# A change to a kernel

A Trainium2 kernel in raw Bass. Each change is traced through the code before it is run; then its result is given, and at the end why.

## The inputs

From the reference program:

~~~python
D_MODEL = 1024
BATCH = 1
SEQ = 512
DEPTH = 2
DEC_BATCH = 8
DEC_SEQ = 4
PAST_LEN = 256
PAGE_SIZE = 128
N_EVEN = (DEPTH + 1) // 2
N_ODD = DEPTH // 2
RET_HEADS = 4
RET_DK = 128
RET_DV = 128
RET_CHUNK = 128
RET_THETA = 10000.0
SG_GROUPS = 4
SG_CH = 128
SG_CHUNK = 128
RET_W = RET_HEADS * RET_DK
SG_W = SG_GROUPS * SG_CH
EVEN_IN = 4 * RET_W + 2 * SG_W
EVEN_OUT = RET_HEADS * RET_DV + SG_W
NSA_HEADS = 16
NSA_KV = 4
HEAD_DIM = D_MODEL // NSA_HEADS
NSA_REP = NSA_HEADS // NSA_KV
NSA_Q_W = NSA_HEADS * HEAD_DIM
NSA_KV_W = 6 * NSA_KV * HEAD_DIM
ODD_IN = NSA_Q_W + NSA_KV_W + 3 * NSA_HEADS
CMP_LEN = 32
CMP_STRIDE = 16
SEL_BLK = 64
SEL_TOPK = 16
SEL_QBLK = 64
WINDOW = 512
WIN_BLK = 128
ROPE_DIM = HEAD_DIM // 4
ROPE_THETA = 500000.0
ATTN_SCALE = HEAD_DIM ** -0.5
D_FF = ((8 * D_MODEL // 3 + 127) // 128) * 128
CONV_W = 3
EPS = 1e-6
NEG = -1e30
FORCE = 1e9
kernel_name = 'retnet_gmlp_nsa_convffn_hybrid_step'
~~~

The reference program's inputs, by name, type and shape:

~~~text
x_prompt: float32 [1, 512, 1024]
x_sample: float32 [8, 4, 1024]
state_ret: float32 [1, 8, 4, 128, 128]
cache_cmp: float32 [1, 20, 128, 2, 4, 64]
cache_sel: float32 [1, 20, 128, 2, 4, 64]
state_win: float32 [1, 8, 256, 2, 4, 64]
state_ffn: float32 [2, 8, 2, 5632]
page_table: int32 [8, 2]
norm_mix_pre: float32 [2, 1024]
norm_mix_post: float32 [2, 1024]
norm_ffn_pre: float32 [2, 1024]
norm_ffn_post: float32 [2, 1024]
e_w_in: float32 [1, 1024, 3072]
e_w_out: float32 [1, 1024, 1024]
e_sg_ln_g: float32 [1, 512]
e_sg_ln_b: float32 [1, 512]
e_sg_w: float32 [1, 4, 128, 128]
e_sg_b: float32 [1, 4, 128]
o_w_in: float32 [1, 1024, 2608]
o_w_out: float32 [1, 1024, 1024]
o_pe_k: float32 [1, 32, 64]
o_pe_v: float32 [1, 32, 64]
o_phi_k: float32 [1, 32, 64, 64]
o_phi_v: float32 [1, 32, 64, 64]
f_w_in: float32 [2, 1024, 5632]
f_conv_w: float32 [2, 3, 5632]
f_conv_b: float32 [2, 5632]
f_w_out: float32 [2, 2816, 1024]
~~~

## The kernel

This version passes the check below. Parts that the changes do not touch are left out, as marked.

~~~python
from contextlib import ExitStack
import numpy as np
import concourse.bass as bass
from concourse import mybir
F32 = mybir.dt.float32
F32R = mybir.dt.float32r
ALU = mybir.AluOpType
ACT = mybir.ActivationFunctionType
AX_X = mybir.AxisListType.X
P = 128
D = 1024
DC = D // P
SEQ, DB, DS = 512, 8, 4
NS = DB * DS
T = NS + SEQ
TH = T // 2
TQ = T // 4
NT = 1 + SEQ // P
RH, DK = 4, 128
# ... lines 20 to 22 left out
PAST, PAGE = 256, 128
NPG = PAST // PAGE
KS = PAST + DS
# ... lines 26 to 31 stand in the diff
BIG = 3e38
UNIT = 2048
THETA_E = 1.0 / (10000.0 ** np.linspace(0.0, 1.0, DK // 2))
# ... lines 35 to 38 left out
def shape_constants():
    pos = np.concatenate([np.tile(PAST + np.arange(DS), DB), np.arange(SEQ)]).astype(np.float64)
# ... lines 41 to 67 left out
    c["same_s"] = same.astype(np.float64)
    c["row_of_s"] = (np.arange(DS)[:, None] == (s % DS)[None, :]).astype(np.float64)
# ... lines 70 to 113 left out
class Order:
    def __init__(self, eng, chain):
        self.eng, self.chain, self.count, self.last = eng, chain, {}, None
    def __call__(self, ins, sem=None):
        sem = self.chain if sem is None else sem
# ... lines 119 to 121 left out
    def wait(self):
        self.eng.wait_ge(*self.last)
def build_program(nc, a, o):
    with ExitStack() as ctx:
        sems = {}
        def sem(name):
            if name not in sems:
                sems[name] = ctx.enter_context(nc.semaphore(name))
            return sems[name]
        place = {"at": 16512}
        def sb(name, shape, dt=F32, at=None):
            size = int(np.prod(shape[1:])) * 4
            size = (size + 31) // 32 * 32
            off = place["at"] if at is None else at
            assert off + size <= nc.sbuf_usable_end, (name, off, size)
            t = nc.alloc_sbuf_tensor_at(name, shape, dt, offset=off)
            if at is None:
                place["at"] = off + size
            return t
# ... lines 141 to 149 left out
        kcs = sb("kcs", [P, DB, 2, NCS])
        vcs = sb("vcs", [2 * NCS, DB, P])
        pe_bias = sb("pe_bias", [P, 2])
        rq, rr = sb("rq", [P, TQ]), sb("rr", [P, TQ])
        R0 = place["at"]
        y = sb("y", [P, DC, T])
        aH, aL = sb("aH", [P, FH, T], F32R), sb("aL", [P, FH, T], F32R)
# ... lines 157 to 160 left out
        gated = sb("gated", [P, T])
# ... lines 162 to 165 left out
        sqf = [conv[:, 0, 0:T], conv[:, 1, 0:T]]
        sqm_t = sb("sqm", [P, 2, T], at=R0 + DC * T * 4)
        sqm = [sqm_t[:, 0, :], sqm_t[:, 1, :]]
        end_ffn = place["at"]
        place["at"] = R0
        qT, kT = sb("qT", [P, RH, T]), sb("kT", [P, RH, T])
        vN, svn = sb("vN", [P, NT, 512]), sb("svn", [P, NT, 512])
        silu_g, uT = sb("silu_g", [P, RH, T]), sb("uT", [P, RH, T])
        kN, qd, st = sb("kN", [P, RH, P]), sb("qd", [P, RH, P]), sb("st", [P, RH, P])
        decay, inner = sb("decay_sb", [P, RH, P]), sb("inner", [P, RH, P])
        sgb, wmT, sgw = sb("sgb", [P, 4, P]), sb("wmT", [P, 4, P]), sb("sgw", [P, 4, P])
        wmS = sb("wmS", [NS, 4, NS])
        cosE, sinE, swp = sb("cosE", [P, T]), sb("sinE", [P, T]), sb("swp", [P, T])
        qdec, qdecs = sb("qdec", [P, RH, P]), sb("qdecs", [P, RH, NS])
        kdec, batch_of = sb("kdec", [P, 8]), sb("batch_of_sb", [NS, DB])
        decs, same_s, row_of_s = sb("decs", [NS, RH, NS]), sb("same_sb", [NS, NS]), sb("row_sb", [4, NS])
        lng, lnb, lnt = sb("lng", [P, 512]), sb("lnb", [P, 512]), sb("lnt", [P, 512])
        tril = sb("tril", [P, P])
        lns = sb("lns", [P, 4, NT * 4])
        vB = sb("vB", [NS, DB, P])
        s0 = sb("s0", [P, DB, 2, P])
        place["at"] = R0
# ... lines 188 to 197 stand in the diff
        kcP, vcP, vcPt = sb("kcP", [P, 2, NCP]), sb("vcP", [NCP, 2, P]), sb("vcPt", [P, 2, NCP])
        qS = sb("qS", [P, DB, 2, 32])
        O1 = place["at"]
        phiK2, phiV2 = sb("phiK2", [P, CL, P]), sb("phiV2", [P, CL, P])
        cPT = sb("cPT", [P, 4, SEQ])
        place["at"] = O1
# ... lines 204 to 210 left out
        place["at"] = O1
        rowsb = sb("rowsb", [P, 2, 2, NPG, 512], at=R0)
        newb = sb("newb", [DS, 2, 2, 512])
        kTs = sb("kTs", [P, 2, 2, KS])
        mask_s, pair_of = sb("mask_s_sb", [P, KS]), sb("pair_of_sb", [P, 2, NCS])
        sms, prs, pTs = sb("sms", [P, 2, KS]), sb("prs", [P, 2, KS]), sb("pTs", [P, 2, 3, P])
        css, csm, cpb = sb("css", [P, DB, NCS]), sb("csm", [P, DB]), sb("cpb", [P, DB, 2, NCS])
        cpTs = sb("cpTs", [2 * NCS, DB, P])
# ... lines 219 to 223 left out
        yout = sb("yout", [P, NT, D], at=R0 + DC * T * 4 + 64)
        gemm = [ctx.enter_context(nc.psum_tensor(f"gemm{n}", [P, 2, 512], F32)) for n in range(2)]
        misc = ctx.enter_context(nc.psum_tensor("misc", [P, 4, 512], F32))
        b4, b5, b6, b7 = (misc[:, n, :] for n in range(4))
# ... lines 228 to 230 left out
        def by4(ap):
            return ap.rearrange("p (a b) -> p a b", a=4)
# ... lines 233 to 239 left out
        root_ready, rec_ready, rstd_ready = sem("root_ready"), sem("rec_ready"), sem("rstd_ready")
        x_ready, y_scaled = sem("x_ready"), sem("y_scaled")
        pe_c, act_c, dve_c, pool_c = sem("pe_chain"), sem("act_chain"), sem("dve_chain"), sem("pool_chain")
        loads = sem("first_loads")
# ... lines 244 to 251 stand in the diff
        ln_var, ln_root, svn_ready = sem("ln_var"), sem("ln_root"), sem("svn_ready")
        swapped, roped = sem("swapped"), sem("roped")
        k_turned, k_ready, in_done, in_ready, qd_ready = sem("k_turned"), sem("k_ready"), sem("in_done"), sem("in_ready"), sem("qd_ready")
# ... lines 255 to 282 left out
        RS = misc[:, 1:3, 0:TH]
        N_BAR = 4
        block = ctx.enter_context(nc.Block())
        def meet(eng, order, n):
            order(eng.drain(), phase)
            eng.wait_ge(phase, N_BAR * (n + 1))
# ... lines 289 to 295 left out
        def unit_source(u):
# ... lines 297 to 301 left out
            elif kind == "odd_in":
# ... lines 303 to 305 left out
            elif kind == "ffn_in":
# ... lines 307 to 323 left out
        for u in range(len(UNITS)):
            total[u % 2] += 16 * (2 if UNITS[u][0] == "ffn_in" else 1)
            landed.append(total[u % 2])
# ... lines 327 to 332 stand in the diff
                    sp.dma_start(dst, src).then_inc(raw_ready[u % 2], 16)
        @block.tensor
        def _(pe):
            order = Order(pe, pe_c)
            def turn(out, in_, sem_=None, k=P, base=0):
                ins = pe.transpose(out, in_, ident[base:base + k, base:base + k])
                if sem_ is not None:
                    order(ins, sem_)
                return ins
# ... lines 342 to 344 left out
            def feature_chunk(u, j, nk, xh, xl, fill=None):
# ... lines 346 to 348 left out
                for k in range(nk):
                    if fill is not None:
                        pe.wait_ge(h_ready, DC * fill + k + 1)
                    at = k * width + (j * P if width == 256 else 0)
                    wh, wl = wH[:, u % 2, at:at + P], wL[:, u % 2, at:at + P]
                    for part, (w, x) in enumerate(((wh, xh), (wh, xl), (wl, xh))):
                        for n in range(2):
                            ins = pe.matmul(gemm[c % 2][:, n, 0:TH], w, x[:, k, n * TH:(n + 1) * TH],
                                            start=(k == 0 and part == 0), stop=(k == nk - 1 and part == 2))
                order(ins, gemm_done)
            def token_chunk(u, t, width=256, fill=None):
# ... lines 360 to 362 left out
                for k in range(DC):
# ... lines 364 to 367 left out
                    for part, (x, w) in enumerate(((xh, wh), (xh, wl), (xl, wh))):
                        ins = pe.matmul(gemm[c % 2][:, 0, 0:width], x, w,
# ... lines 370 to 373 left out
            def square_sum(n, m, sq):
                pe.wait_ge(sq_ready, DC * n + m + 1)
                if m == 0 and n:
                    pe.wait_ge(root_ready, n)
                for q in range(4):
                    ins = pe.matmul(b4[32 * q:32 * q + 32, 0:TQ], mean_d[:, :], sq[m % 2][:, q * TQ:(q + 1) * TQ],
                                    start=(m == 0), stop=(m == DC - 1))
                order(ins, sq_used)
            def spread_rstd(n):
                pe.wait_ge(rec_ready, n + 1)
                for q in range(4):
                    ins = pe.matmul(misc[:, 1 + q // 2, (q % 2) * TQ:(q % 2 + 1) * TQ], spread[:, q, :], rr[:, :],
                                    start=True, stop=True)
                order(ins, rstd_ready)
            pe.wait_ge(loads, LOADS)
            pe.wait_ge(consts, 3)
            for dc in range(DC):
                if dc >= 2:
                    pe.wait_ge(xt_ready, dc - 1)
                for t in range(4):
                    turn(misc[:, dc % 2, t * P:(t + 1) * P], xin[:, t + 1, dc * P:(dc + 1) * P])
# ... lines 395 to 437 stand in the diff
                lo, hi = chunk_cols(c)
                pe.wait_ge(roped, 8)
                if c:
                    pe.wait_ge(k_ready, c)
                for h in range(RH):
                    turn(b4[:, h * P:(h + 1) * P], kT[:, h, lo:hi], k_turned if h == RH - 1 else None)
                if c:
                    pe.wait_ge(in_ready, c)
                for h in range(RH):
                    ins = pe.matmul(b5[:, h * P:(h + 1) * P], kT[:, h, lo:hi], qT[:, h, lo:hi], start=True, stop=True)
# ... lines 448 to 460 left out
                for h in range(RH):
                    ins = pe.matmul(b7[:, h * P:(h + 1) * P], kN[:, h, :], vN[:, c + 1, h * P:(h + 1) * P], start=True, stop=True)
                order(ins, st_done)
            def retention_sample():
                pe.wait_ge(k_ready, 4)
                for h in range(RH):
                    turn(b4[0:NS, h * P:(h + 1) * P], kT[:, h, 0:NS], k_turned if h == RH - 1 else None)
                pe.wait_ge(in_ready, 4)
                for h in range(RH):
                    ins = pe.matmul(b5[0:NS, h * NS:(h + 1) * NS], kT[:, h, 0:NS], qT[:, h, 0:NS], start=True, stop=True)
# ... lines 471 to 476 left out
                for h in range(RH):
# ... lines 478 to 487 left out
                    if h:
                        pe.wait_ge(s0_ready, h)
# ... lines 490 to 505 stand in the diff
                if UNITS[u][3] == 5:
                    for t in range(NT):
                        token_chunk(u, t)
# ... lines 509 to 514 stand in the diff
                    retention(n - 8)
            retention_sample()
            pe.wait_ge(s0_ready, RH)
            pe.wait_ge(o_ev, 5)
            for h in range(RH):
                pe.wait_ge(hsq, h + 1)
                for n in range(2):
                    ins = pe.matmul(misc[32 * h:32 * h + 32, n, 0:TH], mean_k[:, :], swp[:, n * TH:(n + 1) * TH],
# ... lines 523 to 525 left out
            for h in range(RH):
                if h:
                    pe.wait_ge(ret_ready, h)
                for n in range(2):
                    ins = pe.matmul(misc[:, 2 + n, 0:TH], spread[:, h, :], kT[:, 1, n * TH:(n + 1) * TH], start=True, stop=True)
                order(ins, hspread)
            pe.wait_ge(svn_ready, 1)
            for c in range(NT):
                if c >= 2:
                    pe.wait_ge(mix_ready, c - 1)
                for g in range(4):
                    if c == 0:
                        ins = pe.matmul(misc[:, 0, g * NS:(g + 1) * NS], svn[0:NS, 0, g * P:(g + 1) * P], wmS[:, g, :], start=True, stop=True)
                    else:
                        ins = pe.matmul(misc[:, c % 2, g * P:(g + 1) * P], svn[:, c, g * P:(g + 1) * P], wmT[:, g, :], start=True, stop=True)
                order(ins, mixed)
            meet(pe, order, 1)
            def project_out(first, fill, n):
                for i in range(4):
                    unit(first + i)
                    for j in range(2):
                        feature_chunk(first + i, j, DC, hH, hL, fill if i == j == 0 else None)
                        if 2 * i + j:
                            square_sum(n, 2 * i + j - 1, sqm)
                square_sum(n, DC - 1, sqm)
                spread_rstd(n)
# ... lines 552 to 746 left out
            for m in finish_turn:
                pe.wait_ge(x_ready, DC * (FINAL_POST + 1))
                for half in range(2):
# ... lines 750 to 753 left out
                    for z, t in enumerate(tiles):
                        w = NS if t == 0 else P
                        turn(misc[0:w, n % 2, z * P:(z + 1) * P],
                             xT[:, m, tile_start(t):tile_start(t) + w], out_turned if z == len(tiles) - 1 else None)
        @block.scalar
        def _(act):
            order = Order(act, act_c)
            def activate(out, in_, func, sem_=None, **kw):
                order(act.activation(out, in_, func, **kw), sem_)
            def split_hi(u):
# ... lines 764 to 768 left out
                activate(unit_view(wH, u), unit_view(raw, u), ACT.Copy, hi_ready)
# ... lines 770 to 773 left out
            def root(n):
# ... lines 775 to 777 left out
                activate(rq[:, :], b4[:, 0:TQ], ACT.Sqrt, root_ready, bias=eps[:, 0:1])
            def fill_hi(fill, k, src):
                if k == 0 and fill:
                    act.wait_ge(gemm_done, FIRST_CHUNK[FILL_AFTER[fill]])
                activate(hH[:, k, :], src, ACT.Copy, h_hi)
            def norm_fill(pf, fill):
                for k in range(DC):
                    act.wait_ge(ht_ready, DC * pf + k + 1)
                    fill_hi(fill, k, y[:, k, :])
            def chunk_ready(c):
                act.wait_ge(gemm_done, c + 1)
                return gemm[c % 2]
            split_hi(0)
# ... lines 791 to 822 stand in the diff
                what = UNITS[u][2]
                for j in range(UNITS[u][3]):
                    c = FIRST_CHUNK[u] + j
                    if what < 4:
# ... lines 827 to 830 left out
                        activate(halves(swp[0:64, :]), ps[64:128, :, 0:TH], ACT.Copy)
                        activate(halves(swp[64:128, :]), ps[0:64, :, 0:TH], ACT.Copy, swapped)
                    elif what in (6, 7):
                        activate(halves(silu_g[:, 2 * (what - 6) + j, :]), chunk_ready(c)[:, :, 0:TH], ACT.Silu, evacuated[c % 2])
                    elif what in (8, 9):
                        activate(halves(uT[:, 2 * (what - 8) + j, :]), chunk_ready(c)[:, :, 0:TH], ACT.Copy, evacuated[c % 2])
                if n == 1:
                    act.wait_ge(ln_var, 1)
                    activate(lns[:, 2, :], lns[:, 1, :], ACT.Sqrt, ln_root, bias=eps[:, 0:1], scale=1.0 / P)
# ... lines 840 to 846 left out
            activate(halves(kT[:, 0, :]), misc[:, 0:2, 0:TH], ACT.Sqrt, hroot, bias=eps[:, 0:1])
            for k in range(DC):
                if k < 4:
                    act.wait_ge(ret_ready, k + 1)
                elif k == 4:
                    act.wait_ge(mix_ready, NT)
                fill_hi(1, k, qT[:, k, :] if k < 4 else uT[:, k - 4, :])
            meet(act, order, 1)
            def project_out(first, n):
                for i in range(4):
                    split_hi(first + i + 1)
                    for j in range(2):
                        c, m = FIRST_CHUNK[first + i] + j, 2 * i + j
                        activate(halves(y[:, m, :]), chunk_ready(c)[:, :, 0:TH], ACT.Copy, evacuated[c % 2])
# ... lines 861 to 1030 left out
            order.wait()
# ... lines 1032 to 1037 left out
            for n in range(2 * DC):
# ... lines 1039 to 1043 left out
                else:
                    activate(yout[:, 2:5, m * P:(m + 1) * P], misc[:, 1, 0:3 * P].rearrange("p (t f) -> p t f", t=3), ACT.Copy, out_ev)
        @block.vector
        def _(dve):
# ... lines 1048 to 1053 left out
            def rec(n):
                dve.wait_ge(root_ready, n + 1)
                if n:
                    dve.wait_ge(rstd_ready, n)
                order(dve.reciprocal(rr[:, :], rq[:, :]), rec_ready)
                dve.wait_ge(rstd_ready, n + 1)
# ... lines 1060 to 1062 left out
            def norm_fill(n, fill):
                rec(n)
                for k in range(DC + 1):
                    if k < DC:
                        order(dve.scalar_tensor_tensor(halves(y[:, k, :]), halves(xT[:, k, :]), gains[:, k, NORM_GAIN[n]:NORM_GAIN[n] + 1],
                                                       RS, ALU.mult, ALU.mult), ht_ready)
                    if k:
                        fill_lo(fill, k - 1, y[:, k - 1, :])
            def residual(n):
                rec(n)
                for k in range(DC + 1):
                    if k < DC:
                        order(dve.scalar_tensor_tensor(halves(y[:, k, :]), halves(y[:, k, :]), gains[:, k, NORM_GAIN[n]:NORM_GAIN[n] + 1],
                                                       RS, ALU.mult, ALU.mult), y_scaled)
# ... lines 1077 to 1079 left out
                order.wait()
            dve.wait_ge(xt_turned, DC)
            order(dve.tensor_copy(xT[:, :, 0:NS], misc[:, 2, 0:DC * NS].rearrange("p (c t) -> p c t", c=DC)), gain_ready)
# ... lines 1083 to 1097 stand in the diff
                order.wait()
                order(dve.tensor_reduce(lns[:, 3, :], allx, AX_X, ALU.add))
                order.wait()
                order(dve.tensor_scalar(lns[:, 0, :], lns[:, 3, :], -1.0 / P, None, ALU.mult))
                order.wait()
                order(dve.tensor_tensor(allx, allx, per_group(0), ALU.add))
                for t in range(NT):
                    order.wait()
                    order(dve.tensor_tensor(lnt[:, :], svn[:, t, :], svn[:, t, :], ALU.mult))
                    order.wait()
                    order(dve.tensor_reduce(lns[:, 1, 4 * t:4 * t + 4], by4(lnt[:, :]), AX_X, ALU.add),
# ... lines 1109 to 1111 left out
                order.wait()
                order(dve.tensor_tensor(allx, allx, per_group(3), ALU.mult))
                for op, vec in ((ALU.mult, lng), (ALU.add, lnb)):
                    order.wait()
                    order(dve.tensor_tensor(svn[:, :, :], svn[:, :, :], vec[:, :].unsqueeze(1).to_broadcast([P, NT, 512]), op),
                          svn_ready if vec is lnb else None)
            def rope(c, what, j):
# ... lines 1119 to 1122 left out
                order(dve.scalar_tensor_tensor(halves(dst[:, h, :]), gemm[c % 2][:, :, 0:TH], scale, halves(cosE[:, :]),
                                               ALU.mult, ALU.mult), evacuated[c % 2])
                order(dve.scalar_tensor_tensor(swp[:, :], swp[:, :], scale, sinE[:, :], ALU.mult, ALU.mult))
                order.wait()
                order(dve.tensor_tensor(dst[:, h, :], dst[:, h, :], swp[:, :], ALU.add), roped)
            def retention(c):
# ... lines 1129 to 1132 left out
                order(dve.tensor_tensor(kN[:, :, :], by4(b4), kdec[:, 0:4].unsqueeze(2).to_broadcast([P, 4, P]), ALU.mult), k_ready)
                order(dve.tensor_tensor(qd[:, :, :], qT[:, :, lo:hi], qdec[:, :, :], ALU.mult), qd_ready)
                dve.wait_ge(in_done, c + 1)
                order(dve.tensor_tensor(inner[:, :, :], by4(b5), decay[:, :, :], ALU.mult), in_ready)
                dve.wait_ge(o_done, c + 1)
                order(dve.tensor_copy(qT[:, :, lo:hi], by4(b6)), o_ev)
                dve.wait_ge(st_done, c + 1)
                if c == 0:
                    order(dve.tensor_copy(st[:, :, :], by4(b7)), st_ready)
                else:
                    for h in range(RH):
                        order(dve.scalar_tensor_tensor(st[:, h, :], st[:, h, :], float(GAMMA[h] ** P), b7[:, h * P:(h + 1) * P],
                                                       ALU.mult, ALU.add), st_ready if h == RH - 1 else None)
            def retention_sample():
                dve.wait_ge(k_turned, 5)
                order(dve.tensor_tensor(kN[0:NS, :, :], by4(b4[0:NS, :]), kdec[0:NS, 4:8].unsqueeze(2).to_broadcast([NS, 4, P]), ALU.mult), k_ready)
                order(dve.tensor_tensor(qd[:, :, 0:NS], qT[:, :, 0:NS], qdecs[:, :, :], ALU.mult), qd_ready)
                dve.wait_ge(in_done, 5)
                order(dve.tensor_tensor(inner[0:NS, :, 0:NS], b5[0:NS, 0:4 * NS].rearrange("p (h i) -> p h i", h=4), decs[:, :, :], ALU.mult), in_ready)
                for h in range(RH):
                    if h:
                        dve.wait_ge(s0_done, h)
                    order(dve.tensor_tensor(vB[:, :, :], vN[0:NS, 0, h * P:(h + 1) * P].unsqueeze(1).to_broadcast([NS, DB, P]),
                                            batch_of[:, :].unsqueeze(2).to_broadcast([NS, DB, P]), ALU.mult), vb_ready)
                    dve.wait_ge(s0_done, h + 1)
                    for bb, bank in enumerate((b7, b4)):
                        part = s0[:, 4 * bb:4 * bb + 4, h % 2, :]
                        order(dve.scalar_tensor_tensor(part, part, float(GAMMA[h] ** DS), by4(bank), ALU.mult, ALU.add),
# ... lines 1161 to 1163 left out
            for n in range(12):
# ... lines 1165 to 1167 left out
                for j in range(UNITS[u][3]):
# ... lines 1169 to 1171 left out
                    elif what in (4, 5, 10, 11):
                        dve.wait_ge(gemm_done, c + 1)
                        dst = vN if what < 6 else svn
# ... lines 1175 to 1180 stand in the diff
            dve.wait_ge(hroot, 1)
            order(dve.reciprocal(kT[:, 1, :], kT[:, 0, :]), hrec)
            for h in range(RH):
                dve.wait_ge(hspread, h + 1)
                order(dve.tensor_tensor(halves(qT[:, h, :]), halves(qT[:, h, :]), misc[:, 2:4, 0:TH], ALU.mult))
                order.wait()
                order(dve.tensor_tensor(qT[:, h, :], qT[:, h, :], silu_g[:, h, :], ALU.mult), ret_ready)
            for c in range(NT):
# ... lines 1189 to 1191 left out
                ps = misc[:, c % 2, 0:4 * w].rearrange("p (g i) -> p g i", g=4)
                if c:
                    order(dve.tensor_tensor(kT[:, :, 0:P], ps, sgb[:, :, :], ALU.add))
                else:
                    for g in range(4):
                        order(dve.tensor_tensor(kT[:, g, 0:NS].rearrange("p (b i) -> p b i", b=DB), ps[:, g, :].rearrange("p (b i) -> p b i", b=DB),
                                                sgb[:, g, 0:DS].unsqueeze(1).to_broadcast([P, DB, DS]), ALU.add))
                order.wait()
                order(dve.tensor_tensor(uT[:, :, cols], uT[:, :, cols], kT[:, :, 0:w], ALU.mult), mix_ready)
                order.wait()
            for k in range(DC):
                fill_lo(1, k, qT[:, k, :] if k < 4 else uT[:, k - 4, :])
            meet(dve, order, 1)
# ... lines 1205 to 1207 left out
            def ffn(layer):
                first = F0 if layer == 0 else F1
                for half in range(2):
                    for i in range(FH):
                        u, e = first + half * (FH + DC) + i, (2 * layer + half) * FH + i
                        U = up[e % 2]
                        for j in range(2):
                            w = rows_t[:, i, 32 * (2 * j + half):32 * (2 * j + half) + 32]
                            dve.wait_ge(tap0, 2 * e + j + 1)
                            order(dve.scalar_tensor_tensor(conv[:, j, :], U[:, j, 1:1 + CW], w[:, 17:18], conv[:, j, :], ALU.mult, ALU.add))
                            order.wait()
# ... lines 1219 to 1244 left out
            order.wait()
            meet(dve, order, 2)
            for n in range(11):
# ... lines 1248 to 1250 left out
                if what in (4, 6, 8, 0, 1, 2, 3):
# ... lines 1252 to 1264 left out
                    order.wait()
                    order(dve.tensor_tensor(x1, ta, tb, ALU.subtract))
                    order(dve.tensor_tensor(x2, tc, td, ALU.add), o_ropes)
                    order.wait()
            order(dve.memset(qS[:, :, :, :], 0.0))
            dve.wait_ge(qs_turned, 1)
            order.wait()
# ... lines 1272 to 1275 left out
            def mask(n):
# ... lines 1277 to 1283 left out
                if n % 8 == 0:
# ... lines 1285 to 1290 left out
                    order.wait()
                    order(dve.tensor_reduce(cmx[:, :], cs[:, :, :], AX_X, ALU.max))
                    order.wait()
                    order(dve.tensor_tensor(cs[:, :, :], cs[:, :, :], cmx[:, :].unsqueeze(2).to_broadcast([P, R, NCP]), ALU.subtract), c_sub)
            def scale(n):
# ... lines 1296 to 1300 left out
                order.wait()
                gate = gN[:, qt + 1, (br + 1) * 16 + g * R + r:(br + 1) * 16 + g * R + r + 1]
                order(dve.tensor_scalar(pr[:, n % 2, 0:keys], pr[:, n % 2, 0:keys], rscale[:, n % 2:n % 2 + 1], gate, ALU.mult, ALU.mult), scaled)
                if n % 8 == 0:
                    dve.wait_ge(c_exped, n // 8 + 1)
                    order(dve.tensor_reduce(crs[:, 0, :], cs[:, :, :], AX_X, ALU.add))
                    order.wait()
                    order(dve.tensor_tensor(cs[:, :, :], cs[:, :, :], cvalid[:, qt, :].unsqueeze(1).to_broadcast([P, R, NCP]), ALU.mult))
                    order(dve.reciprocal(crs[:, 1, :], crs[:, 0, :]))
                    order.wait()
                    order(dve.tensor_tensor(crs[:, 0, :], crs[:, 1, :], gN[:, qt + 1, g * R:(g + 1) * R], ALU.mult))
                    order.wait()
# ... lines 1313 to 1345 left out
            order.wait()
# ... lines 1347 to 1349 left out
            order.wait()
            order(dve.reciprocal(rsc[:, :, 2], rss[:, :, 2]))
            order.wait()
            dve.wait_ge(gs_in, GS_LOADS)
            order(dve.tensor_tensor(rsc[:, :, 2], rsc[:, :, 2], gS[:, :, 0], ALU.mult))
            order.wait()
            order(dve.tensor_tensor(css[:, :, :], css[:, :, :], rsc[:, :, 2].unsqueeze(2).to_broadcast([P, DB, NCS]), ALU.mult))
            order.wait()
            for j in range(2):
                order(dve.tensor_tensor(cpb[:, :, j, :], css[:, :, :], pair_of[:, j, :].unsqueeze(1).to_broadcast([P, DB, NCS]), ALU.mult),
                      z_ready if j else None)
            for b in range(DB):
                for br in range(2):
# ... lines 1363 to 1366 left out
                    order(dve.tensor_tensor_reduce(sms[:, br, :], gemm[0][:, br, 0:KS], mask_s[:, :], -SCALE, BIG, ALU.add, ALU.min,
                                                   nms[:, b, br:br + 1]), s_masked)
                for br in range(2):
# ... lines 1370 to 1372 left out
                    order.wait()
                    order(dve.tensor_scalar(prs[:, br, :], prs[:, br, :], rsc[:, b, br:br + 1], gS[:, b, br + 1:br + 2], ALU.mult, ALU.mult), s_scaled)
            dve.wait_ge(o_hi, 17)
            order(dve.tensor_tensor(hL[:, :, 0:NS], oSt[:, :, :], hH[:, :, 0:NS].bitcast(F32), ALU.subtract), o_lo)
            meet(dve, order, 5)
            project_out(O_OUT)
            residual(5)
            norm_fill(6, 4)
# ... lines 1381 to 1383 left out
        def _(pool):
# ... lines 1385 to 1389 left out
                             (gin[4:6, :], a["norm_ffn_pre"]), (gin[6:8, :], a["norm_ffn_post"])):
                pool.dma_start(dst, src).then_inc(loads, 16)
# ... lines 1392 to 1414 stand in the diff
                             (kdec[:, :], a["kdecay"]), (batch_of[:, :], a["batch_of"]), (same_s[:, :], a["same_s"]), (row_of_s[:, :], a["row_of_s"]),
                             (tril[:, :], a["tril_t"]), (cosE[:, :], a["cos_even"]), (sinE[:, :], a["sin_even"]),
                             (sgw[:, :, :], a["e_sg_w"][0].rearrange("g i j -> i g j")),
                             (sgb[:, :, :], by4(a["e_sg_b"].rearrange("n g i -> n (g i)").to_broadcast([P, 4 * P]))),
                             (lng[:, :], a["e_sg_ln_g"].to_broadcast([P, 512])), (lnb[:, :], a["e_sg_ln_b"].to_broadcast([P, 512]))):
                pool.dma_start(dst, src).then_inc(e_in, 16)
# ... lines 1421 to 1436 left out
            meet(pool, order, 1)
            def ffn(layer):
# ... lines 1439 to 1443 left out
                order.wait()
# ... lines 1445 to 1482 left out
            order.wait()
            for phi, name in ((phiK2, "o_phi_k"), (phiV2, "o_phi_v")):
                for g in range(2):
                    pool.dma_start(phi[64 * g:64 * g + 64, :, 64 * g:64 * g + 64], a[name][0].rearrange("l d e -> d l e")).then_inc(o_in, 16)
            win_out = o["win_sample"][0].rearrange("b s z g d -> b s (z g d)")
            pool.dma_start(win_out[:, 0:PAST, :], a["state_win"][0].rearrange("b s z g d -> b s (z g d)")).then_inc(rows_out_done, 16)
            pool.wait_ge(o_ropes, 7)
            for br, name in enumerate(("cmp_rows", "sel_rows", "win")):
# ... lines 1491 to 1495 left out
                else:
                    for b in range(DB):
                        pool.dma_start(win_out[b, PAST:KS, :], kvN[DS * b:DS * (b + 1), 0, 512 * br:512 * br + 512]).then_inc(rows_out_done, 16)
# ... lines 1499 to 1504 left out
            meet(pool, order, 3)
            for dst, src in ((causal[:, :], a["causal"]), (cmask[:, :, :], by4(a["cmp_mask"])), (cvalid[:, :, :], by4(a["cmp_valid"]))):
# ... lines 1507 to 1510 left out
            meet(pool, order, 4)
            order(pool.memset(gS[:, :, :], 0.0))
            order.wait()
            for g in range(G):
                for r in range(R):
                    at = 32 * g + DS * r
                    pool.dma_start(gS[at:at + DS, :, :], scratch.rearrange("(b n) h e -> n h b e", b=DB)[:, g * R + r, :, :]).then_inc(gs_in, 16)
            for dst, src in ((mask_s[:, :], a["mask_s"]), (pair_of[:, :, :], a["pair_of"].rearrange("p (j m) -> p j m", j=2))):
                pool.dma_start(dst, src).then_inc(gs_in, 16)
            for b in range(DB):
                if b >= 2:
                    pool.wait_ge(os_done, b - 1)
                for pg in range(NPG):
                    page = pool.value_load(a["page_table"][b:b + 1, pg:pg + 1], min_val=0, max_val=N_POOL - 1)
                    pool.dma_start(rowsb[:, b % 2, 0, pg, :], a["cache_sel"][0, page].rearrange("t z g d -> t (z g d)")).then_inc(row_in[b % 2], 16)
                pool.dma_start(rowsb[:, b % 2, 1, :, :], a["state_win"][0, b].rearrange("(q t) z g d -> t q (z g d)", q=NPG)).then_inc(row_in[b % 2], 16)
                pool.dma_start(newb[:, b % 2, :, :], kvN[DS * b:DS * (b + 1), 0, 512:1536].rearrange("s (e w) -> s e w", e=2)).then_inc(row_in[b % 2], 16)
            meet(pool, order, 5)
            ffn(1)
            pool.wait_ge(out_ev, 2 * DC)
            pool.dma_start(o["y_sample"].rearrange("b s d -> (b s) d"), yout[0:NS, 0, :]).then_inc(out_stored, 16)
            pool.dma_start(o["y_prompt"][0].rearrange("(t p) d -> p t d", p=P), yout[:, 1:NT, :]).then_inc(out_stored, 16)
# ... lines 1533 to 1539 stand in the diff
ODD_LOADS = 16 * 6
BIN_LOADS = 16 * 3
ROWS_OUT = 16 * (1 + 3 + 2 + DB)
# ... lines 1543 to 1569 left out
~~~

## The check

Each version is built for the chip and then run in the instruction-level simulator with its race detector on. The run must end, and the outputs must be finite and agree with the reference within bounds. A version can fail by a data race, a semaphore race, a deadlock, NaN or inf, wrong values, a read of memory that it has not written, or a refusal by the build. The simulator fills memory that was never written with NaN and refuses most reads of bytes that still belong to an earlier tile. The race detector takes semaphore waits and drains, with what follows from them, as order. Queue order serves between TensorE's matmuls and transposes, except in the row-tile case below; on another engine it does not order a compute instruction's write after an earlier compute instruction's read, whatever the distance. It also counts as data races, when nothing orders them, two engines on one PSUM bank and 32-partition quadrant, reads included; two matmuls from different row tiles of one tiling mode into one bank and quadrant; and two Pool instructions in which different Q7 cores both read or both write the same 16 partitions, the cores being counted from each operand's start partition. A wait on an engine's compute instruction covers its earlier compute instructions. Most reads of SBUF or PSUM bytes last written under another tensor's name are refused, padding included.

## Change 1, to the kernel above

~~~diff
--- before.py
+++ after.py
@@ -26,6 +26,7 @@
 NCP = (SEQ - 32) // 16 + 1
 NCS = (PAST + DS - 32) // 16 + 1
 CL = 32
+NBLK = (2 * DB + 1) * NCS
 EPS = 1e-6
 SCALE = HD ** -0.5
 NEG = -1e30
@@ -188,10 +189,10 @@
         xin = sb("xin", [P, NT, D])
         gin = sb("gin", [8, D])
         phiK, phiV = sb("phiK", [P, CL, P]), sb("phiV", [P, CL, P])
-        cT = sb("cT", [P, 2, DB, PAST])
-        pages = sb("pages", [P, 4, 256])
-        peT, pe_in = sb("peT", [P, 2, CL]), sb("pe_in", [CL, 2, P])
-        vct = sb("vct", [P, DB, 2, NCS])
+        cT = sb("cT", [P, 2, 2 * DB + 1, PAST])
+        pages = sb("pages", [P, 4, 512])
+        pe_in = sb("pe_in", [CL, 2, P])
+        vct = sb("vct", [P, DB, 2, NCS], at=R0 + (DC + 2) * T * 4)
         place["at"] = R0
         qN, kvN, gN = sb("qN", [P, NT, D]), sb("kvN", [P, NT, 3 * 512]), sb("gN", [P, NT, 48])
         cosO, sinO, rt = sb("cosO", [P, NT, 8]), sb("sinO", [P, NT, 8]), sb("rt", [P, 4, NT * 32])
@@ -244,8 +245,8 @@
         consts = sem("consts_set")
         xt_turned, xt_ready, gain_turned, gain_ready = sem("xt_turned"), sem("xt_ready"), sem("gain_turned"), sem("gain_ready")
         phi_in, page_in = sem("phi_in"), [sem(f"page_in{n}") for n in range(4)]
-        page_turned, page_ev = sem("page_turned"), sem("page_ev")
-        pe_turned, pe_ev, bias_done, bias_ev = sem("pe_turned"), sem("pe_ev"), sem("bias_done"), sem("bias_ev")
+        page_turned, page_ev, pe_in_land = sem("page_turned"), sem("page_ev"), sem("pe_in_land")
+        pe_clear, phi_clear, pe_turned, pe_ev, bias_ev = sem("pe_clear"), sem("phi_clear"), sem("pe_turned"), sem("pe_ev"), sem("bias_ev")
         cmp_done, cmp_ev, vct_turned, vct_ev = sem("cmp_done"), sem("cmp_ev"), sem("vct_turned"), sem("vct_ev")
         e_in = sem("e_in")
         gate_turned, gate_ready, gates_s, gates_sev = sem("gate_turned"), sem("gate_ready"), sem("gates_s"), sem("gates_sev")
@@ -327,6 +328,12 @@
         @block.sync
         def _(sp):
             for u in range(LAST_UNIT):
+                if u == 2:
+                    sp.wait_ge(phi_clear, 2)
+                    for z, phi in enumerate((phiK, phiV)):
+                        name = ("o_phi_k", "o_phi_v")[z]
+                        for g in range(2):
+                            sp.dma_start(phi[64 * g:64 * g + 64, :, 64 * g:64 * g + 64], a[name][0].rearrange("l d e -> d l e")).then_inc(phi_in, 16)
                 if u >= 2:
                     sp.wait_ge(lo_ready, u - 1)
                 for dst, src in unit_source(u):
@@ -395,43 +402,41 @@
                 turn(misc[:, 2, dc * NS:(dc + 1) * NS], xin[0:NS, 0, dc * P:(dc + 1) * P], xt_turned, k=NS)
             for dc in range(DC):
                 turn(misc[:, 3, dc * 8:(dc + 1) * 8], gin[:, dc * P:(dc + 1) * P], gain_turned if dc == DC - 1 else None, k=8)
+            pe.wait_ge(gain_ready, 2)
+            pe.wait_ge(pe_in_land, 64)
+            pe.wait_ge(xt_ready, DC)
+            for z in range(2):
+                turn(misc[:, 0, 32 * z:32 * z + CL], pe_in[:, z, :], pe_turned, k=CL)
+            for n in range(DB * NPG):
+                bank = (n + 1) % 4
+                pe.wait_ge(page_in[n % 4], 16 * (n // 4 + 1))
+                if n >= 4:
+                    pe.wait_ge(page_ev, n - 3)
+                elif n == 3:
+                    pe.wait_ge(pe_ev, 1)
+                for zj in range(4):
+                    turn(misc[:, bank, zj * P:(zj + 1) * P], pages[:, n % 4, zj * P:(zj + 1) * P], page_turned if zj == 3 else None)
+            pe.wait_ge(page_ev, DB * NPG)
+            pe.wait_ge(pe_clear, 1)
             pe.wait_ge(phi_in, PHI_LOADS)
-            pe.wait_ge(gain_ready, 2)
             for z in range(2):
-                turn(b7[:, 32 * z:32 * z + CL], pe_in[:, z, :], pe_turned, k=CL)
-            pe.wait_ge(pe_ev, 1)
-            for z in range(2):
-                for l in range(CL):
-                    ins = pe.matmul(b7[:, 128 + z:129 + z], (phiK, phiV)[z][:, l, :], peT[:, z, l:l + 1],
-                                    start=(l == 0), stop=(l == CL - 1))
-                order(ins, bias_done)
-            pe.wait_ge(bias_ev, 1)
-            for z in range(2):
-                for b in range(DB):
-                    for pg in range(NPG):
-                        n = (z * DB + b) * NPG + pg
-                        pe.wait_ge(page_in[n % 4], 16 * (n // 4 + 1))
-                        if n >= 2:
-                            pe.wait_ge(page_ev, n - 1)
-                        for j in range(2):
-                            turn(misc[:, n % 2, j * P:(j + 1) * P], pages[:, n % 4, j * P:(j + 1) * P],
-                                 page_turned if j else None)
-                pe.wait_ge(page_ev, (z + 1) * DB * NPG)
                 if z:
                     pe.wait_ge(cmp_ev, 1)
                 for l in range(CL):
-                    ins = pe.matmul(b7[:, 0:2 * DB * NCS], (phiK, phiV)[z][:, l, :],
-                                    cT[:, :, :, :].rearrange("p j b t -> p (j b) t")[:, :, l:l + 16 * (NCS - 1) + 1:16],
-                                    start=(l == 0), stop=(l == CL - 1))
-                order(ins, cmp_done)
+                    ins = pe.matmul(b7[:, 0:NBLK], (phiK, phiV)[z][:, l, :],
+                                    cT[:, z, :, l:l + 16 * (NCS - 1) + 1:16], start=(l == 0), stop=(l == CL - 1))
+                    if l == CL - 1:
+                        order(ins, cmp_done)
+                    elif z == 0 and l % 3 == 2 and l // 3 < DC:
+                        square_sum(0, l // 3, sqm)
+                    elif z == 1 and l == 2:
+                        spread_rstd(0)
             pe.wait_ge(cmp_ev, 2)
             for b in range(DB):
-                turn(misc[0:2 * NCS, b // 4, (b % 4) * P:(b % 4 + 1) * P], vct[:, b, :, :].rearrange("p j m -> p (j m)"),
+                turn(gemm[1][0:2 * NCS, b // 4, (b % 4) * P:(b % 4 + 1) * P], vct[:, b, :, :].rearrange("p j m -> p (j m)"),
                      vct_turned if b == DB - 1 else None)
+            pe.wait_ge(vct_ev, 1)
             meet(pe, order, 0)
-            for m in range(DC):
-                square_sum(0, m, sqm)
-            spread_rstd(0)
             def chunk_cols(c):
                 return (NS + P * c, NS + P * (c + 1))
             def retention(c):
@@ -490,16 +495,16 @@
                     for bb, bank in enumerate((b7, b4)):
                         ins = pe.matmul(bank, kN[0:NS, h, :], vB[:, 4 * bb:4 * bb + 4, :], start=True, stop=True)
                     order(ins, s0_done)
-            pe.wait_ge(e_in, E_LOADS)
-            for g in range(4):
-                turn(b7[:, g * P:(g + 1) * P], sgw[:, g, :], gate_turned if g == 3 else None)
-            pe.wait_ge(gate_ready, 1)
-            pe.wait_ge(rstd_ready, 1)
+            def gate_weights():
+                pe.wait_ge(e_in, E_LOADS)
+                for g in range(4):
+                    turn(b7[:, g * P:(g + 1) * P], sgw[:, g, :], gate_turned if g == 3 else None)
+                pe.wait_ge(gate_ready, 1)
+                for g in range(4):
+                    ins = pe.matmul(b5[0:NS, g * NS:(g + 1) * NS], row_of_s[:, :],
+                                    wmT[0:4, g, 0:4].unsqueeze(1).to_broadcast([4, DB, 4]), start=True, stop=True)
+                order(ins, gates_s)
             pe.wait_ge(h_ready, DC)
-            for g in range(4):
-                ins = pe.matmul(b5[0:NS, g * NS:(g + 1) * NS], row_of_s[:, :],
-                                wmT[0:4, g, 0:4].unsqueeze(1).to_broadcast([4, DB, 4]), start=True, stop=True)
-            order(ins, gates_s)
             for n in range(12):
                 u = E_IN + n
                 unit(u)
@@ -509,6 +514,8 @@
                 else:
                     for j in range(2):
                         feature_chunk(u, j, DC, hH, hL)
+                if n == 2:
+                    gate_weights()
                 if n == 7:
                     pe.wait_ge(gates_sev, 1)
                 if n >= 8:
@@ -791,32 +798,31 @@
             for dc in range(DC):
                 act.wait_ge(xt_turned, dc + 1)
                 activate(xT[:, dc, NS:T], misc[:, dc % 2, :], ACT.Copy, xt_ready)
+            act.wait_ge(pe_clear, 1)
             act.wait_ge(pe_turned, 2)
-            activate(peT[:, :, :], b7[:, 0:64].rearrange("p (z l) -> p z l", z=2), ACT.Copy, pe_ev)
-            act.wait_ge(bias_done, 2)
-            activate(pe_bias[:, :], b7[:, 128:130], ACT.Copy, bias_ev)
-            for z in range(2):
-                if z:
-                    act.wait_ge(cmp_done, 1)
-                for b in range(DB):
-                    for pg in range(NPG):
-                        n = (z * DB + b) * NPG + pg
-                        act.wait_ge(page_turned, n + 1)
-                        activate(cT[:, :, b, pg * PAGE:(pg + 1) * PAGE], misc[:, n % 2, 0:2 * P].rearrange("p (j t) -> p j t", j=2),
-                                 ACT.Copy, page_ev)
-                act.wait_ge(cmp_done, z + 1)
-                act.wait_ge(bias_ev, 1)
-                activate((kcs, vct)[z][:, :, :, :].rearrange("p b j m -> p j b m"),
-                         b7[:, 0:2 * DB * NCS].rearrange("p (j b m) -> p j b m", j=2, b=DB), ACT.Identity, cmp_ev,
-                         bias=pe_bias[:, z:z + 1])
-            act.wait_ge(vct_turned, 1)
-            activate(vcs[:, :, :], misc[0:2 * NCS, 0:2, :].rearrange("p a (b e) -> p (a b) e", b=4), ACT.Copy, vct_ev)
-            meet(act, order, 0)
+            activate(cT[:, :, 2 * DB, 0:CL], misc[:, 0, 0:64].rearrange("p (z l) -> p z l", z=2), ACT.Copy, pe_ev)
+            for n in range(DB * NPG):
+                b, pg = n // NPG, n % NPG
+                act.wait_ge(page_turned, n + 1)
+                activate(cT[:, :, 0:2 * DB, :].rearrange("p z (j b) t -> p z j b t", j=2)[:, :, :, b, pg * PAGE:(pg + 1) * PAGE],
+                         misc[:, (n + 1) % 4, :].rearrange("p (z j t) -> p z j t", z=2, j=2), ACT.Copy, page_ev)
             act.wait_ge(gain_ready, 2)
             for m in range(DC):
                 square(0, m, xT[:, m, :], sqm)
             root(0)
+            def take_blocks(z):
+                act.wait_ge(cmp_done, z + 1)
+                activate(pe_bias[:, z:z + 1], b7[:, 2 * DB * NCS:2 * DB * NCS + 1], ACT.Copy, bias_ev)
+                act.wait_ge(bias_ev, z + 1)
+                activate((kcs, vct)[z][:, :, :, :].rearrange("p b j m -> p j b m"),
+                         b7[:, 0:2 * DB * NCS].rearrange("p (j b m) -> p j b m", j=2, b=DB), ACT.Identity, cmp_ev,
+                         bias=pe_bias[:, z:z + 1])
+            take_blocks(0)
             norm_fill(0, 0)
+            take_blocks(1)
+            act.wait_ge(vct_turned, 1)
+            activate(vcs[:, :, :], gemm[1][0:2 * NCS, 0:2, :].rearrange("p a (b e) -> p (a b) e", b=4), ACT.Copy, vct_ev)
+            meet(act, order, 0)
             for n in range(12):
                 u = E_IN + n
                 split_hi(u + 1)
@@ -1083,15 +1089,16 @@
             dve.wait_ge(gain_turned, 1)
             order(dve.tensor_copy(gains[:, :, :], misc[:, 3, 0:DC * 8].rearrange("p (c t) -> p c t", c=DC)), gain_ready)
             split_lo(0)
+            norm_fill(0, 0)
             meet(dve, order, 0)
-            norm_fill(0, 0)
-            dve.wait_ge(e_in, E_LOADS)
-            dve.wait_ge(gate_turned, 1)
-            order(dve.tensor_tensor(wmT[:, :, :], by4(b7), tril[:, :].unsqueeze(1).to_broadcast([P, 4, P]), ALU.mult), gate_ready)
-            dve.wait_ge(gates_s, 1)
-            order(dve.tensor_tensor(wmS[:, :, :], b5[0:NS, 0:4 * NS].rearrange("p (g i) -> p g i", g=4),
-                                    same_s[:, :].unsqueeze(1).to_broadcast([NS, 4, NS]), ALU.mult), gates_sev)
+            def gate_weights():
+                dve.wait_ge(gate_turned, 1)
+                order(dve.tensor_tensor(wmT[:, :, :], by4(b7), tril[:, :].unsqueeze(1).to_broadcast([P, 4, P]), ALU.mult), gate_ready)
+                dve.wait_ge(gates_s, 1)
+                order(dve.tensor_tensor(wmS[:, :, :], b5[0:NS, 0:4 * NS].rearrange("p (g i) -> p g i", g=4),
+                                        same_s[:, :].unsqueeze(1).to_broadcast([NS, 4, NS]), ALU.mult), gates_sev)
             def layer_norm():
+                dve.wait_ge(e_in, E_LOADS)
                 allx = svn[:, :, :].rearrange("p t (g c) -> p (t g) c", g=4)
                 def per_group(row):
                     return lns[:, row, :].unsqueeze(2).to_broadcast([P, 4 * NT, P])
@@ -1175,6 +1182,8 @@
                         order(dve.tensor_copy(dst[:, j, 256 * (what % 2):256 * (what % 2) + 256], gemm[c % 2][:, 0, 0:256]), evacuated[c % 2])
                 if n == 1:
                     layer_norm()
+                elif n == 2:
+                    gate_weights()
                 if n >= 8:
                     retention(n - 8)
             retention_sample()
@@ -1392,23 +1401,21 @@
             order(pool.memset(mean_d[:, :], 1.0 / D), consts)
             order(pool.memset(mean_k[:, :], 1.0 / DK), consts)
             order(pool.memset(eps[:, :], EPS), consts)
-            def load_phi(phiK, phiV, pe_in, sem_):
-                for phi, name in ((phiK, "o_phi_k"), (phiV, "o_phi_v")):
-                    order(pool.memset(phi[:, :, :], 0.0))
-                order.wait()
-                for z, (phi, name) in enumerate(((phiK, "o_phi_k"), (phiV, "o_phi_v"))):
-                    for g in range(2):
-                        pool.dma_start(phi[64 * g:64 * g + 64, :, 64 * g:64 * g + 64], a[name][0].rearrange("l d e -> d l e")).then_inc(sem_, 16)
-                        pool.dma_start(pe_in[:, z, 64 * g:64 * g + 64], a[("o_pe_k", "o_pe_v")[z]][0]).then_inc(sem_, 16)
-            load_phi(phiK, phiV, pe_in, phi_in)
             for z in range(2):
-                for b in range(DB):
-                    for pg in range(NPG):
-                        n = (z * DB + b) * NPG + pg
-                        if n >= 4:
-                            pool.wait_ge(page_turned, n - 3)
-                        page = pool.value_load(a["page_table"][b:b + 1, pg:pg + 1], min_val=0, max_val=N_POOL - 1)
-                        pool.dma_start(pages[:, n % 4, :], a["cache_cmp"][0, page, :, z].rearrange("t g d -> t (g d)")).then_inc(page_in[n % 4], 16)
+                for g in range(2):
+                    pool.dma_start(pe_in[:, z, 64 * g:64 * g + 64], a[("o_pe_k", "o_pe_v")[z]][0]).then_inc(pe_in_land, 16)
+            order(pool.memset(cT[:, :, 2 * DB, :], 0.0), pe_clear)
+            def load_page(n):
+                if n >= 4:
+                    pool.wait_ge(page_turned, n - 3)
+                page = pool.value_load(a["page_table"][n // NPG:n // NPG + 1, n % NPG:n % NPG + 1], min_val=0, max_val=N_POOL - 1)
+                pool.dma_start(pages[:, n % 4, :], a["cache_cmp"][0, page].rearrange("t z g d -> t (z g d)")).then_inc(page_in[n % 4], 16)
+            for n in range(4):
+                load_page(n)
+            for phi in (phiK, phiV):
+                order(pool.memset(phi[:, :, :], 0.0), phi_clear)
+            for n in range(4, DB * NPG):
+                load_page(n)
             meet(pool, order, 0)
             for dst, src in ((decay[:, :, :], by4(a["decay"])), (decs[:, :, :], by4(a["decay_s"])),
                              (qdec[:, :, :], by4(a["qdecay"].to_broadcast([P, 4 * P]))), (qdecs[:, :, :], by4(a["qdecay_s"].to_broadcast([P, 4 * NS]))),
@@ -1533,7 +1540,7 @@
             pool.wait_ge(out_stored, 32)
             pool.wait_ge(rows_stored, 64 * N_FFN_HALVES)
 LOADS = 16 * 8
-PHI_LOADS = 16 * 8
+PHI_LOADS = 16 * 4
 E_LOADS = 16 * 15
 ROWS_LAND = 16 * 12
 N_POOL = (DB * NPG * 5 + 3) // 4
~~~

### Trace

1. Hunks in order.
- `NBLK = (2*DB+1)*NCS`: NCS = (260-32)//16+1 = 15, so NBLK = 255.
- Layout: cT becomes [P,2,17,256]; pages [P,4,512]; peT goes; vct is placed at R0+(DC+2)*T*4.
- Semaphores: pe_in_land, pe_clear, phi_clear added; bias_done removed.
- SP: four phi DMAs before unit 2.
- PE: turns of pe_in into bank 0 of misc, 16 page turns over four banks, cmp matmuls with square_sum and spread_rstd between them, vct turned into gemm[1], gate_weights moved after n == 2.
- ACT: peT copied into cT block 16, pages copied, squares and root before the meet, take_blocks.
- DVE: norm_fill before the meet, gate_weights after layer_norm.
- Pool: pe_in loads, memsets, pages. PHI_LOADS = 64.

2. Counts. phi_in: 2×2 DMAs×16 = 64, equal to PHI_LOADS. pe_in_land: 4×16 = 64. phi_clear: two memsets, `wait_ge(phi_clear, 2)`. pe_turned: the z loop signals each time, and ACT waits for 2. page_in[n%4]: one DMA per page, and waits at 16·(n//4+1) give 16, 32, 48, 64. Page n+4 is issued after `page_turned >= n+1`, which follows the complete receipt of page n. These agree.

3. Banks of misc. Pages use bank (n+1)%4: n=0 takes bank 1, n=1 bank 2, n=2 bank 3, n=3 bank 0, n=4 bank 1. Earlier users: banks 0/1 held xT turns, closed by `pe.wait_ge(xt_ready, DC)`; bank 2 the sample turns and bank 3 the gains, both closed by gain_ready >= 2. Bank 0 holds the pe turns until pe_ev; n == 3 waits for pe_ev >= 1. n >= 4 waits for page_ev >= n-3, the copy of page n-4 in the same bank. So n=4 waits 1, n=15 waits 12. PE and ACT never meet in a bank.

4. cT contents. Page view `(j b)` of 16 blocks has index j·8+b, and bank order z, j, t matches the row `(z g d)` of 512 with two pairs j per z. Block 16 gets columns 0..31 from pe; the rest is zero. The matmul reads columns l..l+224 step 16, so m=0 at block 16 reads peT[l] and other m read l+16m. For l<16, m=1 reads column l+16, which is pe but only makes an unused output. Column 2·DB·NCS = 240 of b7 is block 16, m=0: the sum of phi_l·pe_l, the old bias. Largest column 31+224 = 255, in range. The memset precedes ACT's write by `act.wait_ge(pe_clear, 1)`.

5. Does the output order match? The matmul's columns are (block, m) = (j b) m, and take_blocks views `(j b m)`. Moving operand [P,17,15], 255 columns in one bank: legal. Stationary phi is [P,128]. Data types remain F32 as before.

6. Does square_sum share b4 = bank 0 with something live? `pe.wait_ge(page_ev, 16)` precedes, so page copies are done. Its outputs start at partitions 32q of bank 0, while cmp goes to b7 = bank 3. square_sum m is called for l=2,5,...,23: l//3 = 0..7, all eight. The accumulating group in bank 3 is not disturbed. Column tiles differ, row tile is the same full K. root writes rq after a left-out wait on sq_used.

7. spread_rstd at z=1, l=2 writes banks 1 and 2 of misc with rr; DVE's rec waits root_ready. Bank 3 is accumulating cmp meanwhile, a different bank. DVE's scalar_tensor_tensor reads RS = misc[:,1:3] while PE writes bank 3; ACT reads bank 3 only after cmp_done. Before z=1, PE waits cmp_ev >= 1, ACT's take_blocks(0), which ACT runs after root(0). root needs all eight square sums, all inside z=0. No cycle.

8. take_blocks: bias_ev reaches z+1 after the copy; then Identity signals cmp_ev. take_blocks(1) comes after norm_fill(0,0) on ACT, which needs ht_ready from DVE, which needs rstd_ready from z=1, l=2. PE goes on without ACT. ACT's fill_hi writes hH; fill 0 has no gemm wait. No cycle.

9. SBUF overlap. y is at R0, DC·T·4 = 8·544·4 = 17408 bytes; sqm follows, 2·T·4 = 4352 bytes; vct at R0+10·T·4 = 21760, size 8·2·15·4 = 960, ending at 22720. xin at R0: NT=5 ×1024×4 = 20480; then gin 4096 to 24576; phiK from 24576. So y covers xin[0..17408), sqm covers xin's tail and 1280 bytes of gin, and vct lies in gin's bytes 1280..2240.

Are the overwrites ordered after the reads? xin and gin are read by PE turns, complete before gain_ready 2 and xt_ready DC. ACT's square waits `gain_ready, 2`, whose gain turn is PE's last of those reads; PE's turns finish in order. vct is written after cmp_done 2. y's first write by DVE follows rstd_ready. Ordered.

10. Are the reads of sqm/y/vct in time? sqm[m%2] is rewritten in a left-out body of square; the sq_used wait is not printed there. vct is fully written, columns j b m, then turned after cmp_ev >= 2. y is rewritten later by project_out, not before meet. The e_in loads, after meet 0, write qT... tables above R0; do they hit y? qT, kT span the first 2·4·544·4 = 17408 bytes, exactly y. vN follows. After meet 0, ACT and DVE have finished norm_fill, so y is dead. vct is read by PE before meet 0, with vct_ev waited.

11. Space: cT is 2·17·256·4 = 34816, up from 16384; pages 8192, up from 4096; phi 2·16384. From R0: 24576+32768+34816+8192 = 100352, plus pe_in 1024 = 101376. The even phase from R0: qT..uT 4·8704 plus vN, svn 20480 = 55296, then kN..inner 10240, sgb/wmT/sgw 6144, wmS 512, cos/sin/swp 6528, and so on, plus vB 4096 and s0 8192. That is near 108 KB, above the new region, so the peak does not rise from it.

12. gemm[1] for vct: halves b//4 in banks of gemm[1], [30,128] each. Its later use by chunk 1 follows vct_ev and the meet.

13. SP at u == 2 waits phi_clear 2, from Pool after load_page(0..3), which have no page_turned wait. `raw` loads 0 and 1 precede. PE's page loop does not need phi. phi DMAs write diagonal blocks after both memsets. Off-diagonal zeros are seen by PE through phi_in, following phi_clear. Pool memset of phi has no earlier owner in those bytes. In the simulator the phi load is a strided DMA with runs of 64 floats, as before.

14. Pool neighbours. The cT memset and phi memsets all start at partition 0 on 128 partitions, so each core keeps its own slice. pe_clear, phi_clear use distinct semaphores: only one incrementer each. `order.wait()` after memsets is gone; SP's wait replaces it. PE waits pe_clear too.

15. gate_weights moved. PE n=2: turns sgw to b7, DVE makes wmT, PE reads b5 with gate_ready, gates_sev. b7 was read by take_blocks, before meet 0. b5 = bank 1 was RS, read by DVE before meet. DVE's layer_norm at n=1 waits for e_in; wmT's tril and same_s are then covered. At n=2 DVE runs its two chunk evacuations first, if any, then gate_weights. PE's order at n=2 is chunks, then gate_weights, and PE waits gate_ready while DVE may be in layer_norm, which needs ln_root from ACT at n==1: ACT does that before its n=2 chunks, with no need of PE. No cycle.

Rope reads cosE and kdec, under e_in by DVE's queue after layer_norm? Units 0 and 1 must be the token ones: PE reads svn, and `what` 10/11 for layer_norm at n == 1 says so. So rope is later than e_in. wmT's row operand wmT[0:4,...] is K=4, row_of_s K=4: row tile 0, bank 1, while nothing else is in it.

16. `pe.wait_ge(rstd_ready, 1)` was dropped, and h_ready DC implies the norm. RS banks 1, 2 are read by DVE before meet 0. b5 and b6 are safe.

17. hH/hL and fill_lo(0) before meet: hL has no unprinted region conflict shown. DVE's split_lo(0) precedes norm_fill; SP's u=2 waits lo_ready >= 1, which does not depend on norm. ACT split_hi for unit 1 comes after the meet, as before.

18. Weighing: no fault follows from printed lines. The riskiest access is sqm and vct over xin and gin; the refusal of "bytes last written under another tensor's name" is closed by full writes first, and the order by `act.wait_ge(gain_ready, 2)`. Next is b4 shared by pages and square sums, closed by `pe.wait_ge(page_ev, DB * NPG)`. Unprinted bodies of square and root leave some doubt. The forecast is a pass.

Verdict before the run: it passes the check (chance of passing: 77 in 100).

### Result

The version passed the check.

## Why change 1 passed

A near version failed with a data race:

~~~text
PsumBankConflict: PSUM bank conflict (core 0): PE WRITE(misc) and the earlier Activation READ(misc) both use PSUM bank 4, partitions 0-31, and nothing orders them: the earlier instruction is Activation instruction #8 and engine PE is only synchronized with Activation instructions through #7.
Prior Instruction I-13884 : ACT Activation wait:S[xt_turned]>=7 out=[dt.float32@xT_49_set+3296:[[4352, 128], [1, 512]]] in=[dt.float32@misc_set:[[2048, 128], [1, 512]], 0, 1, 0] func=ActivationFunctionType.Copy  update:S[xt_ready]++1
[cut]
~~~

From that version to this one:

~~~diff
--- before.py
+++ after.py
@@ -405,4 +405,5 @@
             pe.wait_ge(gain_ready, 2)
             pe.wait_ge(pe_in_land, 64)
+            pe.wait_ge(xt_ready, DC)
             for z in range(2):
                 turn(misc[:, 0, 32 * z:32 * z + CL], pe_in[:, z, :], pe_turned, k=CL)
~~~

The place most likely to break is PE's first write back into bank 0 of `misc` after the transposes of x. The change moves the `pe_in` turns from `b7` to `misc[:, 0, ...]`, a bank that the xT turns had used and that ACT empties with `activate(xT[:, dc, NS:T], misc[:, dc % 2, :], ACT.Copy, xt_ready)`. Inside the xT loop PE waits only for `xt_ready >= dc - 1`, so at dc = 7 it has seen six copies. `pe.wait_ge(gain_ready, 2)` follows DVE's copies and says nothing of ACT. The line `pe.wait_ge(xt_ready, DC)` supplies the last two copies, dc = 6 in bank 0 and dc = 7 in bank 1.

The near version lacks only that line. Its message names the ACT copy with `wait:S[xt_turned]>=7`, which is dc = 6, reading misc in PSUM bank 4, the first bank of misc; PE is synchronized only through the Activation instruction before it. The PE writer is cut from the message; it is likely the first `pe_in` turn.

In the earlier kernel `pe_in` went to `b7`. Its page turns came to bank 0 only after `pe_ev` and `bias_ev`, which ACT signals after all its xT copies. The rule is in the message and the PSUM page: two engines on one bank and quadrant need an order, reads included.

On a chip. No chip run of this version is shown, and a pass in the simulator leaves that open.

The trace in hindsight. The forecast was right. Step 3 decided it: it lists the earlier users of banks 0/1 and closes them with `pe.wait_ge(xt_ready, DC)`, the line the near version lacks.

Step 11 is false: the even phase is "near 108 KB, above the new region". Its printed buffers sum to 101376 bytes from R0, exactly the new region's 101376; the peak still does not rise from it.

Step 15 is wrong that "PE reads b5": PE's matmuls write `b5` after `gate_ready`, and DVE reads it to make `wmS`. It also gives `kdec` to rope, while in the printed lines the retention functions read it. Step 10 has the `e_in` loads write `qT`, which is not among their fifteen printed destinations. None of these slips changes the forecast.

Step 10 on the rewrite of `sqm` and step 6 on `rq` rested on left-out bodies, and step 15 inferred the unit order from an unprinted `UNITS`. The pass settles these for the simulator only. Step 18 ranked `sqm` and `vct` over `xin` and `gin` as riskiest, whereas the near run broke at bank 0.

To carry over. When a change moves a PE write into a PSUM bank that another engine empties in a loop, count how many of that engine's copies PE has actually waited for; a loop that waits two trips behind leaves the last two unordered, and a wait on a third engine that has not itself waited for them does not cover them.
